# A change to a kernel

A Trainium2 kernel in raw Bass. Each change is traced through the code before it is run; then its result is given, and at the end why.

## The inputs

From the reference program:

~~~python
D_MODEL = 1024
BATCH = 1
SEQ = 1024
DEPTH = 1
DSA_HEADS = D_MODEL // 128
DSA_HEAD_DIM = 64
DSA_LATENT = D_MODEL // 8
IDX_HEADS = 4
IDX_DIM = 32
TOPK_MAX = 256
DIFF_HEADS = D_MODEL // 256
DIFF_QK_DIM = 64
DIFF_V_DIM = 2 * DIFF_QK_DIM
DSA_OUT = DSA_HEADS * DSA_HEAD_DIM
DIFF_OUT = DIFF_HEADS * DIFF_V_DIM
MIX_WIDTH = DSA_OUT + DIFF_OUT
IN_SPLITS = (DSA_HEADS * DSA_HEAD_DIM,
             DSA_LATENT,
             IDX_HEADS * IDX_DIM,
             IDX_DIM,
             IDX_HEADS,
             DIFF_HEADS * 2 * DIFF_QK_DIM,
             DIFF_HEADS * 2 * DIFF_QK_DIM,
             DIFF_HEADS * DIFF_V_DIM)
IN_WIDTH = sum(IN_SPLITS)
Q_BLOCK = 128
N_GROUPS = 4
EXPERTS_PER_GROUP = 8
N_EXPERTS = N_GROUPS * EXPERTS_PER_GROUP
EXPERT_TOPK = 2
D_EXPERT = D_MODEL // 4
EPS = 1e-6
kernel_name = "hybrid_dsa_diffattn_hmoe_block"
_drawn_inputs = setup_inputs
def setup_inputs(seed: int = 0) -> dict:
    key = jax.random.key(seed)
    ks = jax.random.split(key, 26)
    f32 = jnp.float32
    D = D_MODEL
    def nrm(k, shape, std):
        return jax.random.normal(k, shape, f32) * std
    def gain(k, shape):
        return 1.0 + 0.05 * jax.random.normal(k, shape, f32)
    return {
        "x": nrm(ks[0], (BATCH, SEQ, D), 1.0),
        "c": nrm(ks[1], (BATCH, D), 1.0),
        "w_ada": nrm(ks[2], (DEPTH, D, 6 * D), 0.5 * D ** -0.5),
        "b_ada": nrm(ks[3], (DEPTH, 6 * D), 0.02),
        "g_attn": gain(ks[4], (DEPTH, D)),
        "w_in": nrm(ks[5], (DEPTH, D, IN_WIDTH), D ** -0.5),
        "g_kv": gain(ks[6], (DEPTH, DSA_LATENT)),
        "w_uk": nrm(ks[7], (DEPTH, DSA_HEADS, DSA_LATENT, DSA_HEAD_DIM), DSA_LATENT ** -0.5),
        "w_uv": nrm(ks[8], (DEPTH, DSA_HEADS, DSA_LATENT, DSA_HEAD_DIM), DSA_LATENT ** -0.5),
        "lam_q1": nrm(ks[9], (DEPTH, DIFF_QK_DIM), 0.1),
        "lam_k1": nrm(ks[10], (DEPTH, DIFF_QK_DIM), 0.1),
        "lam_q2": nrm(ks[11], (DEPTH, DIFF_QK_DIM), 0.1),
        "lam_k2": nrm(ks[12], (DEPTH, DIFF_QK_DIM), 0.1),
        "g_sub": gain(ks[13], (DEPTH, DIFF_V_DIM)),
        "w_out": nrm(ks[14], (DEPTH, MIX_WIDTH, D), MIX_WIDTH ** -0.5),
        "g_moe": gain(ks[15], (DEPTH, D)),
        "w_group": nrm(ks[16], (DEPTH, D, N_GROUPS), D ** -0.5),
        "b_group": nrm(ks[17], (DEPTH, N_GROUPS), 0.01),
        "w_router": nrm(ks[18], (DEPTH, D, N_EXPERTS), D ** -0.5),
        "b_router": nrm(ks[19], (DEPTH, N_EXPERTS), 0.01),
        "w_gate": nrm(ks[20], (DEPTH, N_EXPERTS, D, D_EXPERT), D ** -0.5),
        "w_up": nrm(ks[21], (DEPTH, N_EXPERTS, D, D_EXPERT), D ** -0.5),
        "w_down": nrm(ks[22], (DEPTH, N_EXPERTS, D_EXPERT, D), D_EXPERT ** -0.5),
        "g_final": gain(ks[23], (D,)),
    }
def setup_inputs(seed=0):
    import zlib
    import numpy as np
    out = dict(_drawn_inputs(seed))
    spreads = {}
    factors = {'g_kv': 7.386,
     'lam_q1': 8.0,
     'lam_k1': 8.0,
     'lam_k2': 43.744,
     'g_sub': 5.134,
     'g_moe': 3.457,
     'b_group': 8.0,
     'b_router': 8.0,
     'lam_q2': 8.0}
    for name, (base, spread) in spreads.items():
        noise = np.random.default_rng([zlib.crc32(name.encode()), seed]).standard_normal(out[name].shape)
        drawn = base * np.exp(spread * noise) if base else spread * noise
        out[name] = __import__('jax').numpy.asarray(drawn.astype(out[name].dtype))
    for name, factor in factors.items():
        out[name] = (out[name] * factor).astype(out[name].dtype)
    return out
~~~

## The kernel

This version passes the check below. Parts that the changes do not touch are left out, as marked.

~~~python
import math
from contextlib import ExitStack
import concourse.bass as bass
from concourse import mybir
F32 = mybir.dt.float32
I32 = mybir.dt.int32
U32 = mybir.dt.uint32
ALU = mybir.AluOpType
ACT = mybir.ActivationFunctionType
AX_X = mybir.AxisListType.X
# ... lines 11 to 17 stand in the diff
    return [(b, min(b + step, t + 1)) for b in range(0, t + 1, step)]
def half_bank(p):
# ... lines 20 to 28 stand in the diff
                 g_sub, w_out, g_moe, w_group, b_group, w_router, b_router, w_gate, w_up, w_down, g_final, out):
    _, S, D = x.shape
    T = S // P
    KC = D // P
    _, NH, LAT, DH = w_uk.shape
    DV = g_sub.shape[1]
# ... lines 35 to 42 left out
    OFF_LAT = NH * DH
    OFF_FQ = OFF_LAT + LAT + IH * ID + ID + IH
    NIDX = OFF_FQ - OFF_LAT
    DIFF = (w_in.shape[2] - OFF_FQ) // 3
    NDIFF = DIFF // DV
    TOPK = min(256, S // 4)
    T0 = TOPK // P
    EPS = 1e-6
    LAM0 = 0.8 - 0.6 * math.exp(0.0)
    NEG = -1e30
    LOW = -3.0e38
# ... lines 54 to 66 left out
    SLABS = [12, 13] + list(range(12)) + [14, 15]
    UNITS = 4
    NA = 2 * UNITS * T
# ... lines 70 to 79 left out
    first_w, at = [], 0
# ... lines 81 to 87 left out
    sc_off, at = {}, 0
    for t in sel_tiles:
        sc_off[t] = at
        at += P * (t + 1)
    SCW = at
    NS = len(sel_tiles)
# ... lines 94 to 99 left out
    with ctx:
        def sb(name, shape, dt=F32):
            return ctx.enter_context(nc.sbuf_tensor(name, shape, dt))
        def sem(name):
            return ctx.enter_context(nc.semaphore(name))
# ... lines 105 to 117 left out
        HT = sb("HT", [P, KC, S])
        QKV = sb("QKV", [P, 6 * 4096])
        X = sb("X", [P, 8192])
        SC = sb("SC", [P, SCW])
        BIAS = sb("BIAS", [P, 3, S])
        R = sb("R", [P, S])
        ident = sb("ident", [P, P])
        ones = sb("ones", [P, P])
        before = sb("before", [P, P])
# ... lines 127 to 139 left out
        gsub = sb("gsub", [P, DV])
        lam2 = sb("lam2", [P, 4])
        wuk = sb("wuk", [P, NH, DH])
        wuv = sb("wuv", [P, NH, DH])
        wgr = sb("wgr", [P, KC, NR])
        bgr = sb("bgr", [P, NR])
        iw = sb("iw", [P, T, IH])
        tk = sb("tk", [P, 6, NS], U32)
        lim = sb("lim", [P, NS])
# ... lines 149 to 156 stand in the diff
        rt = sb("rt", [P, 14, T])
        falling = sb("falling", [P, NE])
        lst = sb("lst", [P, NT], I32)
        slot = sb("slot", [P, 2, T], I32)
# ... lines 161 to 164 left out
        PS = ctx.enter_context(nc.psum_tensor("PS", [P, 8, BANK], F32))
        vrows = BIAS[0:MODC + 2 * KC, 0, 0:P]
        lamv = BIAS[:, 1, 0:4 * QD].rearrange("p (a n) -> p a n", a=4)
        ada = [QKV[:, 4096 * i:4096 * (i + 1)].rearrange("p (j n) -> p j n", j=KC) for i in range(4)]
        WI = QKV[:, 4 * 4096:4 * 4096 + KC * NIDX].rearrange("p (j n) -> p j n", j=KC)
        halfsum = [BIAS[:, i, BANK:2 * BANK] for i in range(2)]
        brow = QKV[0:1, 18720:18720 + 2 * BANK].rearrange("p (a n) -> p a n", a=2)
        mrow = [QKV[0:1, a:a + BANK] for a in (22560, 23072, 23584, 19744)]
        WIK = QKV[:, 5 * 4096:5 * 4096 + KC * P].rearrange("p (j n) -> p j n", j=KC)
        WD = QKV[:, 5 * 4096 + 1024:5 * 4096 + 1024 + KC * (LAT + IH)].rearrange("p (j n) -> p j n", j=KC)
        XT = X[:, :].rearrange("p (t d) -> p t d", t=T)
        iqT = X[:, 0:S]
        ikT = X[:, S:2 * S]
        ckvT, ckv = X[:, 0:S], X[:, 2 * S:3 * S]
        RL = X[:, 3 * S:5 * S].rearrange("p (a n) -> p a n", a=2)
        WS = X[:, 5 * S:7 * S].rearrange("p (a j n) -> p a j n", a=2, j=KC)
        zero_rows = X[:, 7 * S:8 * S]
        k_at = {"dsa": 0, "diff": 4 * 4096}
        q_at = {"dsa": 2 * 4096, "diff": 3 * 4096}
        vd = QKV[:, 4096:2 * 4096].rearrange("p (t n) -> p t n", t=T)
        vf = QKV[:, 5 * 4096:6 * 4096]
        HF = HT[:, :, :].rearrange("p k n -> p (k n)")
        sc_buf = [X[:, 2 * S * n:2 * S * (n + 1)].rearrange("p (m n) -> p m n", m=2) for n in range(4)]
        PT = [a.rearrange("p (g n) -> p g n", g=4) for a in (HF[:, 0:2048], QKV[:, 5 * 4096:5 * 4096 + 2048])]
        osb, osq = HF[:, 2048:2048 + BANK], HF[:, 2048 + BANK:2048 + BANK + P]
        wo = QKV[:, 3 * 4096:5 * 4096].rearrange("p (k n) -> p k n", k=KC)
        mod_rows = [QKV[:, a:a + D] for a in (22528, 23552, 20480, 21504)]
        rows = mod_rows[0:3] + [R[:, :]]
        gmoe = BIAS[:, 0, :]
        h2 = SC[:, 0:2 * D].rearrange("p (a n) -> p a n", a=2)
        h2T = SC[:, 2 * D:4 * D].rearrange("p (a n) -> p a n", a=2)
        junk = BIAS[:, 1, :]
        proj = BIAS[:, 2, :].rearrange("p (a n) -> p a n", a=2)
        def score_bank(i):
            t = tile_at(i)[2]
            return i % 2 if t < 4 else 0
        def score_banks_free(i):
            both_small = i >= 1 and tile_at(i)[2] < 4 and tile_at(i - 1)[2] < 4
# ... lines 203 to 210 stand in the diff
        def dist(t):
            return R[:, S - P * (t + 1):S]
        consts, pchain = sem("consts"), sem("pchain")
# ... lines 214 to 231 left out
        iqk_ps, iqk_sb, lat_ps, lat_sb, lat_sq, lat_rstd, ckv_done = (
            sem(n) for n in ("iqk_ps", "iqk_sb", "lat_ps", "lat_sb", "lat_sq", "lat_rstd", "ckv_done"))
        ckvT_ps, ckvT_sb = sem("ckvT_ps"), sem("ckvT_sb")
# ... lines 235 to 242 stand in the diff
        wo_in, gf_in = sem("wo_in"), sem("gf_in")
        op_ps, x2_done, x2_sq, x2_rstd, h2_done = (
            sem(n) for n in ("op_ps", "x2_done", "x2_sq", "x2_rstd", "h2_done"))
# ... lines 246 to 260 left out
        gu_at = [QKV[:, 6144 * i:6144 * i + 4096] for i in range(4)] + [SC[:, 0:4096]]
        dn_at = [QKV[:, 6144 * i + 4096:6144 * (i + 1)] for i in range(4)]
        dn_at.append(BIAS[:, 0:2, :].rearrange("p a n -> p (a n)"))
# ... lines 264 to 289 left out
        def gate_up_load(sp, e, b):
            for dst, src in ((gu_at[b][:, 0:2048], wg_d), (gu_at[b][:, 2048:4096], wu_d)):
                sp.dma_start(dst, src[bass.ds(e, 1)].rearrange("o p n -> (o p) n")).then_inc(gu_in[b], 16)
# ... lines 293 to 300 left out
        def _(sp):
# ... lines 302 to 311 left out
            def b_load(r):
                sp.dma_start(brow[:, r % 2, :], b_ada[:, BANK * (4 + r):BANK * (5 + r)]).then_inc(b_in[r % 2], 16)
            def slab_load(i):
                at = P * SLABS[i] + (OFF_FQ - NH * DH if SLABS[i] >= 4 else 0)
                if i >= 2:
                    sp.wait_ge(pj_ps, 2 * (i - 1))
                sp.dma_start(WS[:, i % 2], win_d[:, :, at:at + P]).then_inc(ws_in[i % 2], 16)
# ... lines 319 to 326 left out
            for r in range(NROW):
# ... lines 328 to 332 left out
                sp.dma_start(mod_dram[:, BANK * r:BANK * (r + 1)], mrow[r % 4]).then_inc(row_out[r % 4], 16)
# ... lines 334 to 344 left out
            sp.wait_ge(qk_done, NA)
# ... lines 346 to 348 left out
            sp.wait_ge(pv_done, GROUPS[NA // 2])
            sp.dma_start(mod_rows[0], mod_dram[:, 0:D].partition_broadcast(P).rearrange("p o n -> p (o n)")
                         ).then_inc(vec_in, 16)
            sp.wait_ge(pv_done, GROUPS[NA])
# ... lines 353 to 428 left out
        def _(pool):
# ... lines 430 to 434 left out
            pool.affine_select(out=ident[:, :], in_=ident[:, :], compare_op=ALU.not_equal, fill=1.0, base=0,
                               pattern=[[-1, P]], channel_multiplier=1).then_inc(consts, 1)
            pool.memset(ones[:, :], 1.0).then_inc(consts, 1)
            pool.affine_select(out=before[:, :], in_=before[:, :], compare_op=ALU.is_ge, fill=0.0, base=-1,
                               pattern=[[1, P]], channel_multiplier=-1).then_inc(consts, 1)
            pool.memset(neghalf[:, :], -0.5).then_inc(consts, 1)
            pool.memset(part32[:, :], 1.0 / 32).then_inc(consts, 1)
            pool.iota(iota_p[:, :], pattern=[[1, P]], base=0, channel_multiplier=0,
                      allow_small_or_imprecise_dtypes=True).then_inc(consts, 1)
            pool.iota(iota_t[:, :], pattern=[[1, NT]], base=0, channel_multiplier=0,
                      allow_small_or_imprecise_dtypes=True).then_inc(consts, 1)
            pool.iota(tok[:, :], pattern=[[P, T]], base=0, channel_multiplier=1,
                      allow_small_or_imprecise_dtypes=True).then_inc(consts, 1)
            link(pool.iota(R[:, :], pattern=[[1, S]], base=P - S, channel_multiplier=-1,
                           allow_small_or_imprecise_dtypes=True))
            pool.affine_select(out=R[:, :], in_=R[:, :], compare_op=ALU.is_ge, fill=NEG, base=S - P,
                               pattern=[[-1, S]], channel_multiplier=1).then_inc(consts, 1)
            def rstd(col, n, width, scale=1.0):
                link(pool.tensor_scalar(ss[:, col:col + n], ss[:, col:col + n], 1.0 / width, EPS, ALU.mult, ALU.add))
# ... lines 454 to 482 left out
            for i, t in enumerate(sel_tiles):
                pool.wait_ge(ix_acc, IH * (i + 1))
# ... lines 485 to 507 stand in the diff
                sc = SC[:, sc_off[t]:sc_off[t] + w]
                above, _, run = (a[:, 0:w] for a in sel_tmp[i % 2])
                pool.wait_ge(sel_kept, i + 1)
# ... lines 511 to 533 stand in the diff
            link(pool.tensor_scalar(rows[2], rows[2], 1.0, None, ALU.add))
            pool.wait_ge(gmoe_in, 16)
            pool.tensor_tensor(rows[2], rows[2], gmoe, ALU.mult).then_inc(rows_done, 1)
# ... lines 537 to 583 left out
        def _(act):
            act.dma_start(gkv[:, :], g_kv.partition_broadcast(P).rearrange("p o n -> p (o n)")).then_inc(small_in, 16)
            act.dma_start(gsub[:, :], g_sub.partition_broadcast(P).rearrange("p o n -> p (o n)")).then_inc(small_in, 16)
# ... lines 587 to 594 left out
            act.activation(cexp[:, :], cols[:, MODC:MODC + KC], ACT.Exp, scale=-1.0).then_inc(cexp_done, 1)
            for t in range(T):
# ... lines 597 to 599 left out
                act.activation(BIAS[:, 2, :], XT[:, t, :], ACT.Square, accum_out=ss[:, t:t + 1]).then_inc(sq_done, 1)
            act.dma_start(wuk[:, :, :], w_uk[0].rearrange("h c d -> c h d")).then_inc(small_in, 16)
            act.dma_start(wuv[:, :, :], w_uv[0].rearrange("h c d -> c h d")).then_inc(small_in, 16)
            for g in range(2 * KC):
                half, j = g // KC, g % KC
                act.wait_ge(xt_ps, g + 1)
                act.activation(HT[:, j, BANK * half:BANK * (half + 1)], PS[:, g % 4, :], ACT.Copy).then_inc(xt_act, 1)
            act.wait_ge(xt_act, 2 * KC)
            act.wait_ge(mod_done, 2)
            for j in aff_on_act:
                act.activation(HT[:, j, :], HT[:, j, :], ACT.Identity, bias=mod[:, j:j + 1], scale=sc1[:, j:j + 1]
                               ).then_inc(aff_act, 1)
            act.wait_ge(lam_ready, 2)
            act.activation(lam2[:, 2:4], lam2[:, 0:2], ACT.Exp).then_inc(lam_exp, 1)
            for n in range(4):
                act.wait_ge(iqk_ps, n + 1)
                act.activation((iqT if n < 2 else ikT)[:, BANK * (n % 2):BANK * (n % 2 + 1)], PS[:, n, :], ACT.Copy
                               ).then_inc(iqk_sb, 1)
            for t in range(T):
# ... lines 619 to 621 left out
                act.activation(BIAS[:, 2, 0:LAT], X[:, 2 * S + LAT * t:2 * S + LAT * (t + 1)], ACT.Square,
                               accum_out=ss[:, T + t:T + t + 1]).then_inc(lat_sq, 1)
            for n in range(IH * NS):
# ... lines 625 to 628 left out
                act.activation(RL[:, n % 2, 0:P * (t + 1)],
                               PS[:, 2 * (n % 2):2 * (n % 2) + 2, :].rearrange("p a n -> p (a n)")[:, 0:P * (t + 1)],
                               ACT.Relu, scale=ID ** -0.5).then_inc(ix_relu, 1)
            def keep_projected(p):
                slab = SLABS[p // 2]
                if slab == 8:
                    for i in range(4):
# ... lines 636 to 643 stand in the diff
                act.activation(dst, PS[:, 4 + n % 2, :], ACT.Copy).then_inc(kv_sb, 1)
            for p in range(4):
                keep_projected(p)
            act.wait_ge(ix_acc, IH * NS)
            act.wait_ge(ix_mask, NS)
            for step in range(32):
                act.wait_ge(trial_set, step + 1)
                for k in range(ONACT):
# ... lines 652 to 656 left out
                    act.activation(RL[:, n % 2, 0:w], SC[:, sc_off[t]:sc_off[t] + w], ACT.Sign,
                                   bias=tk[:, 4, i:i + 1].bitcast(F32), scale=-1.0, accum_out=cnt[:, 0, i:i + 1]
                                   ).then_inc(act_counted, 1)
                if step == 0:
                    for r in range(4, NROW):
                        act.wait_ge(arow_ps, r + 1)
                        act.wait_ge(row_out[r % 4], 16)
                        act.activation(mrow[r % 4], PS[0:1, 6 + r % 2, :], ACT.Copy).then_inc(arow_sb, 1)
                if step == 2:
                    for n in range(2):
                        act.wait_ge(ckvT_ps, n + 1)
                        act.activation(ckvT[:, BANK * n:BANK * (n + 1)], PS[:, 4 + n, :], ACT.Copy
# ... lines 669 to 677 left out
                    if 6 <= p < KV + 6:
                        keep_kv(p - 6)
            def exp(i, m):
# ... lines 681 to 687 stand in the diff
                act.wait_ge(tr_done, g + 1)
                if g >= 4:
                    act.wait_ge(pv_done, g - 3)
                act.activation(turned_at(i)[:, g % 4, 0:w], PS[:, 4 + g % 2, 0:w], ACT.Copy).then_inc(pt_act, 1)
            def square(h):
# ... lines 693 to 695 left out
                for k in range(4):
                    if h or k:
                        act.wait_ge(o_square, 4 * h + k)
                    act.activation(osq, PS[:, 6 + h % 2, P * k:P * (k + 1)], ACT.Square,
# ... lines 700 to 711 stand in the diff
            for i in range(NA):
                n = len(groups_of(i))
                for j in range(min(n, 2)):
                    if not on_dve(GROUPS[i] + j):
                        keep_turned(i, j)
                if 7 <= i < NA // 2 + 4 and i % 4 == 3:
                    copy_out((i - 7) // 4)
                elif i > NA // 2 and i % 4 == 0:
                    copy_half((i - NA // 2) // 4 - 1)
                for j in range(2, n):
                    if not on_dve(GROUPS[i] + j):
                        keep_turned(i, j)
                    if i + 3 < NA and j < 4:
                        exp(i + 3, j - 2)
                if i + 3 < NA:
                    for m in range(max(n - 2, 0), 2):
                        exp(i + 3, m)
                if 4 <= i <= NA // 2 and i % 4 == 0:
                    square(i // 4 - 1)
            copy_half(NA // 8 - 1)
            for t in range(T + 1):
                if t < T:
# ... lines 734 to 736 left out
                    act.activation(junk, XT[:, t, :], ACT.Square, accum_out=ss[:, 2 * T + t:2 * T + t + 1]
# ... lines 738 to 749 left out
            def ev_t(e, b):
# ... lines 751 to 753 left out
                act.activation(hgT[b], PS[:, 0:2, :].rearrange("p a n -> p (a n)"), ACT.Copy).then_inc(t_sb, 1)
# ... lines 755 to 759 left out
            def ev_h(e, b):
# ... lines 761 to 763 left out
                act.activation(hidT[b], PS[:, 4 + 3 * b, 0:DE], ACT.Copy).then_inc(ht_sb, 1)
# ... lines 765 to 784 left out
            for t in range(T):
# ... lines 786 to 788 left out
                act.activation(HF[:, 0:D], XT[:, t, :], ACT.Square, accum_out=ss[:, 3 * T + t:3 * T + t + 1]
                               ).then_inc(fin_sq, 1)
        @block.vector
        def _(dve):
            link = Chain(dve, dchain)
# ... lines 794 to 796 left out
            dve.wait_ge(cexp_done, 1)
            link(dve.tensor_scalar(cexp[:, :], cexp[:, :], 1.0, None, ALU.add))
# ... lines 799 to 804 stand in the diff
                dve.tensor_scalar(XT[:, t, :], XT[:, t, :], ss[:, t:t + 1], None, ALU.mult).then_inc(xn_done, 1)
            def ada_sums(b, count):
# ... lines 807 to 828 left out
            for j in range(KC):
                if j not in aff_on_act:
                    dve.tensor_scalar(HT[:, j, :], HT[:, j, :], sc1[:, j:j + 1], mod[:, j:j + 1], ALU.mult, ALU.add
# ... lines 832 to 834 left out
                ada_sums(r, acc_rows)
            dve.wait_ge(small_in, 16 * 10)
# ... lines 837 to 843 stand in the diff
            for r in range(4):
                keep_row(r)
# ... lines 846 to 851 left out
            for n in range(IH * NS):
                t, h = sel_tiles[n // IH], n % IH
                w = P * (t + 1)
                dst = SC[:, sc_off[t]:sc_off[t] + w]
# ... lines 856 to 870 left out
            for i, t in enumerate(sel_tiles):
                w = P * (t + 1)
                dve.memset(lim[:, i:i + 1], float(w - TOPK if i < ONDVE else w - 2 * TOPK + 1)).then_inc(dchain, 1)
            link.n += NS
            dve.wait_ge(ix_mask, NS)
# ... lines 876 to 882 left out
            for step in range(32):
                link(dve.tensor_tensor(trial, u_, bit, ALU.bitwise_or))
                threshold(trial, trial_set, step + 1)
                for i, t in enumerate(sel_tiles[:ONDVE]):
                    w = P * (t + 1)
                    if i >= 3:
                        dve.wait_ge(dchain, link.n + i - 2)
                    dve.tensor_scalar(BIAS[:, i % 3, 0:w], SC[:, sc_off[t]:sc_off[t] + w],
                                      thr.bitcast(F32)[:, i:i + 1], 0.0, ALU.is_lt, ALU.add,
                                      accum_out=cnt[:, 0, i:i + 1]).then_inc(dchain, 1)
                link.n += ONDVE
                dve.tensor_scalar(bit, bit, 1, None, ALU.logical_shift_right).then_inc(dchain, 1)
                link.n += 1
                dve.wait_ge(dchain, link.n)
# ... lines 897 to 900 left out
            for k in range(ONACT):
                i, t = ONDVE + k, sel_tiles[ONDVE + k]
                w = P * (t + 1)
                dve.tensor_scalar(BIAS[:, k, 0:w], SC[:, sc_off[t]:sc_off[t] + w], thr.bitcast(F32)[:, i:i + 1], 0.0,
                                  ALU.is_gt, ALU.add, accum_out=cnt[:, 0, i:i + 1]).then_inc(dchain, 1)
# ... lines 906 to 908 left out
            for a, b, op in ((lo, 0xFFFF, ALU.bitwise_and), (hi, 16, ALU.logical_shift_right)):
                dve.tensor_scalar(a, ua, b, None, op).then_inc(dchain, 1)
            link.n += 2
            dve.wait_ge(dchain, link.n)
# ... lines 913 to 918 left out
            link(dve.tensor_scalar(keep[:, ONDVE:NS], cnt[:, 0, ONDVE:NS], float(TOPK), None, ALU.is_ge))
            link(dve.copy_predicated(ua, keep[:, ONDVE:NS], nxt))
# ... lines 921 to 925 left out
            for i, t in enumerate(sel_tiles):
                w = P * (t + 1)
                sc = SC[:, sc_off[t]:sc_off[t] + w]
                above, on, run = (a[:, 0:w] for a in sel_tmp[i % 2])
                th = thr.bitcast(F32)[:, i:i + 1]
                if i >= 2:
                    dve.wait_ge(sel_done, i - 1)
                dve.tensor_scalar(above, sc, th, 0.0, ALU.is_gt, ALU.add, accum_out=cnt[:, 1, i:i + 1]
                                  ).then_inc(dchain, 1)
                link.n += 1
                link(dve.tensor_scalar(on, sc, th, None, ALU.is_equal))
                dve.tensor_scalar(cnt[:, 1, i:i + 1], cnt[:, 1, i:i + 1], -1.0, float(TOPK), ALU.mult, ALU.add
                                  ).then_inc(dchain, 1)
                link.n += 1
                link(dve.tensor_tensor_scan(run, dist(t), on, 0.0, ALU.max, ALU.add))
# ... lines 941 to 971 stand in the diff
                g, (b0, b1) = GROUPS[i] + j, groups_of(i)[j]
                w = P * (b1 - b0) * (1 if i < NA // 2 else 2)
# ... lines 974 to 977 left out
            def sub_norm(h):
# ... lines 979 to 981 left out
                for k in range(4):
                    dve.scalar_tensor_tensor(out=osb[:, P * k:P * (k + 1)], in0=PS[:, 6 + h % 2, P * k:P * (k + 1)],
                                             scalar=orstd[:, h % 2, k:k + 1], in1=gsub[:, :], op0=ALU.mult,
                                             op1=ALU.mult).then_inc(o_done, 1)
            dve.wait_ge(sel_done, NS)
# ... lines 987 to 992 left out
            for i in range(NA):
                n = len(groups_of(i))
# ... lines 995 to 1092 left out
            dve.tensor_tensor(flat(ri), rank, flat(carry), ALU.add).then_inc(dchain, 1)
# ... lines 1094 to 1101 left out
            dve.tensor_scalar(cap, place, float(FIXED + WIDE), 64.0, ALU.is_lt, ALU.mult).then_inc(dchain, 1)
            dve.scalar_tensor_tensor(out=base, in0=place, scalar=float(FIXED + WIDE), in1=place, op0=ALU.min,
                                     op1=ALU.add).then_inc(dchain, 1)
            link.n += 2
            dve.wait_ge(dchain, link.base + link.n)
            dve.tensor_scalar(cap, cap, 64.0, None, ALU.add).then_inc(dchain, 1)
            dve.tensor_scalar(base, base, 64.0, None, ALU.mult).then_inc(dchain, 1)
            link.n += 2
            dve.wait_ge(dchain, link.base + link.n)
            dve.tensor_tensor(flat(past).rearrange("p (t e) -> p t e", t=T), ri, by_expert(cap), ALU.is_ge
                              ).then_inc(dchain, 1)
            dve.scalar_tensor_tensor(out=ni, in0=count, scalar=float(P - 1), in1=cap, op0=ALU.add, op1=ALU.subtract
                                     ).then_inc(dchain, 1)
            link.n += 2
            dve.tensor_tensor(ri, ri, by_expert(base), ALU.add).then_inc(dchain, 1)
            link.n += 1
            dve.wait_ge(dchain, link.base + link.n)
# ... lines 1119 to 1122 left out
            dve.tensor_tensor(ov_base, ov_end, n_ov, ALU.subtract).then_inc(dchain, 1)
            dve.scalar_tensor_tensor(out=jump, in0=cap, scalar=float(-BODY * P), in1=base, op0=ALU.add, op1=ALU.add
                                     ).then_inc(dchain, 1)
            link.n += 2
            dve.wait_ge(dchain, link.base + link.n)
# ... lines 1128 to 1131 left out
            for k, t_ in enumerate((tmp, em)):
                dve.tensor_tensor(t_, ri, pick[k], ALU.mult).then_inc(dchain, 1)
                link.n += 1
            dve.wait_ge(dchain, link.base + link.n)
            for k, t_ in enumerate((tmp, em)):
                dve.tensor_reduce(place_k[:, k, :], t_, AX_X, ALU.add).then_inc(dchain, 1)
                link.n += 1
            dve.wait_ge(dchain, link.base + link.n)
            link(dve.tensor_copy(slot[:, :, :], place_k))
            dve.tensor_scalar(tile_int, slot[:, :, :], 7, None, ALU.arith_shift_right).then_inc(dchain, 1)
            dve.tensor_scalar(row_int, slot[:, :, :], P - 1, None, ALU.bitwise_and).then_inc(dchain, 1)
            link.n += 2
            dve.wait_ge(dchain, link.base + link.n)
            dve.tensor_copy(rt[:, 7:9, :], tile_int).then_inc(dchain, 1)
            dve.tensor_copy(rt[:, 9:11, :], row_int).then_inc(dchain, 1)
            link.n += 2
            dve.wait_ge(dchain, link.base + link.n)
# ... lines 1149 to 1214 left out
            for t in range(T):
                dve.wait_ge(fin_rstd, 1 if t < T // 2 else t // 2)
                dve.scalar_tensor_tensor(out=XT[:, t, :], in0=XT[:, t, :], scalar=ss[:, 3 * T + t:3 * T + t + 1],
                                         in1=gfin, op0=ALU.mult, op1=ALU.mult).then_inc(fin_done, 1)
        @block.tensor
        def _(pe):
            pe.wait_ge(consts, 9)
            pe.wait_ge(vec_in, 16 * 3)
            nv = MODC + 2 * KC
            pe.transpose(PS[:, 6, 0:nv], vrows, ident[0:nv, 0:nv]).then_inc(cols_ps, 1)
            def turn_x(half):
                pe.wait_ge(xn_done, 4 * half + 4)
                for j in range(KC):
# ... lines 1228 to 1258 left out
            for n in range(4):
                if n == 2:
                    pe.wait_ge(wcopy, 4)
                for j in range(KC):
                    if n == 0 and j in aff_on_act:
                        pe.wait_ge(aff_act, aff_on_act.index(j) + 1)
                    elif n == 0:
                        pe.wait_ge(aff_dve, j + 1 - sum(a < j for a in aff_on_act))
# ... lines 1267 to 1338 left out
            def keys_values(n):
# ... lines 1340 to 1343 left out
                if n < 2 * UNITS:
                    pe.matmul(PS[:, 4 + n % 2, :], wuk[:, n // 2 * 2:n // 2 * 2 + 2, :].rearrange("p h d -> p (h d)"),
                              ckvT[:, BANK * (n % 2):BANK * (n % 2 + 1)], start=True, stop=True).then_inc(kv_ps, 1)
# ... lines 1347 to 1350 left out
            for p in range(4, HALVES):
# ... lines 1352 to 1354 left out
                if p >= 8:
                    pe.wait_ge(pj_sb, p - 3)
                elif p == 4:
                    pe.wait_ge(ix_relu, IH * NS)
                (project if SLABS[p // 2] < 12 else project_rows)(b, p % 2)
                if p == 4:
                    pe.wait_ge(pj_sb, 4)
# ... lines 1362 to 1366 left out
            pe.wait_ge(kv_sb, 2 * UNITS + T)
            pe.wait_ge(pj_sb, 32)
            def qk(i):
                kind, u, t = tile_at(i)
                w, n = P * (t + 1), score_bank(i)
                if i >= 1:
                    pe.wait_ge(max_done, score_banks_free(i))
                for c0 in range(0, w, BANK):
                    c1 = min(c0 + BANK, w)
                    for m in range(2):
                        rows_m = slice(DH * m, DH * (m + 1))
                        q0, k0 = q_at[kind] + S * u + P * t, k_at[kind] + S * u
                        end = pe.matmul(PS[:, 2 * m + n + c0 // BANK, 0:c1 - c0], QKV[rows_m, q0:q0 + P],
                                         QKV[rows_m, k0 + c0:k0 + c1], start=True, stop=True)
                        if c1 == w:
                            end.then_inc(qk_done, 1)
# ... lines 1383 to 1387 left out
            def turn(i, j):
                g, (b0, b1) = GROUPS[i] + j, groups_of(i)[j]
                pe.wait_ge(probs_done, probs_ready(i))
                if g >= 2:
                    kept(g - 2)
                for m in range(1 if i < NA // 2 else 2):
                    for b in range(b0, b1):
                        c0 = P * (b - b0 + m * (b1 - b0))
                        end = pe.transpose(PS[:, 4 + g % 2, c0:c0 + P], sc_buf[i % 4][:, m, P * b:P * (b + 1)],
                                            ident[:, :])
                end.then_inc(tr_done, 1)
# ... lines 1399 to 1406 stand in the diff
                        pe.wait_ge(half_copied, h - NA // 8 - 1)
                kept(g)
                for b in range(b0, b1):
                    if kind == "diff":
                        end = pe.matmul(PS[:, 6 + h % 2, slot], turned_at(i)[:, g % 4, P * (b - b0):P * (b - b0 + 1)],
                                         vf[:, u * S + P * b:u * S + P * (b + 1)], start=(b == 0), stop=(b == t))
                        continue
                    for m in range(2):
                        c0, v0 = P * (b - b0 + m * (b1 - b0)), DH * (2 * u + m)
                        end = pe.matmul(PS[DH * m:DH * (m + 1), 6 + h % 2, slot],
                                         vd[:, b, v0:v0 + DH], turned_at(i)[:, g % 4, c0:c0 + P], start=(b == 0), stop=(b == t))
# ... lines 1418 to 1425 left out
            for i in range(NA):
                n = len(groups_of(i))
                for j in range(min(n, 2)):
                    turn(i, j)
                if i + 3 < NA:
# ... lines 1431 to 1437 left out
            pe.wait_ge(half_copied, NA // 8)
# ... lines 1439 to 1551 left out
def kernel(**inputs):
# ... lines 1553 to 1558 left out
    for name in _INS:
        a = _np.ascontiguousarray(inputs[name])
        arrays[f"in_{name}_dram"] = a
        args.append(nc.dram_tensor(f"in_{name}_dram", a.shape, _mybir.dt.from_np(a.dtype), kind="ExternalInput").ap())
    shape = inputs["x"].shape
    args.append(nc.dram_tensor("out_0_dram", shape, _mybir.dt.float32, kind="ExternalOutput").ap())
# ... lines 1565 to 1567 left out
~~~

## The check

Each version is built for the chip and then run in the instruction-level simulator with its race detector on. The run must end, and the outputs must be finite and agree with the reference within bounds. A version can fail by a data race, a semaphore race, a deadlock, NaN or inf, wrong values, a read of memory that it has not written, or a refusal by the build. The simulator fills memory that was never written with NaN and refuses most reads of bytes that still belong to an earlier tile. The race detector takes semaphore waits and drains, with what follows from them, as order. Queue order serves between TensorE's matmuls and transposes, except in the row-tile case below; on another engine it does not order a compute instruction's write after an earlier compute instruction's read, whatever the distance. It also counts as data races, when nothing orders them, two engines on one PSUM bank and 32-partition quadrant, reads included; two matmuls from different row tiles of one tiling mode into one bank and quadrant; and two Pool instructions in which different Q7 cores both read or both write the same 16 partitions, the cores being counted from each operand's start partition. A wait on an engine's compute instruction covers its earlier compute instructions. Most reads of SBUF or PSUM bytes last written under another tensor's name are refused, padding included.

## Change 1, to the kernel above

~~~diff
--- before.py
+++ after.py
@@ -11,7 +11,7 @@
 P = 128
 BANK = 512
 def tile_at(i):
-    return ("diff", "dsa")[i // 32], i // 8 % 4, 7 - i % 8
+    return ("diff", "dsa")[i // 32], i % 4, 7 - i // 4 % 8
 def groups_of(i):
     kind, _, t = tile_at(i)
     step = 4 if kind == "diff" else 2
@@ -20,9 +20,17 @@
     return 4 + p if p < 4 else p % 4
 def behind(p):
     return 3 + 9 * (p - 4) // 5 if p >= 4 else -1
-FIRST_SPARSE = sum(len(groups_of(i)) for i in range(32))
+def third_groups():
+    g, out = 0, []
+    for i in range(64):
+        n = len(groups_of(i))
+        if i >= 32 and n >= 3:
+            out.append(g + 2)
+        g += n
+    return out
+THIRD = third_groups()
 def on_dve(g):
-    return g >= FIRST_SPARSE and (g - FIRST_SPARSE) % 3 == 2
+    return g in THIRD
 def kept_by_dve(g):
     return sum(on_dve(k) for k in range(g + 1))
 def hybrid_layer(nc, x, c, w_ada, b_ada, g_attn, w_in, g_kv, w_uk, w_uv, lam_q1, lam_k1, lam_q2, lam_k2,
@@ -149,8 +157,10 @@
         up = sb("up", [P, 8, ONACT], U32)
         cnt = sb("cnt", [P, 2, NS])
         nmx = sb("nmx", [P, 4, 2])
-        rs = sb("rs", [P, 4, 2])
+        rs = sb("rs", [P, NA, 2])
         rin = sb("rin", [P, 4, 2])
+        floor = sb("floor", [P, 2, 4])
+        qscale = sb("qscale", [P, UNITS])
         oss = sb("oss", [P, 2, 4])
         orstd = sb("orstd", [P, 2, 4])
         logits = sb("logits", [P, T, NR])
@@ -203,8 +213,9 @@
             return 2 * (i - 1) if both_small else 2 * i
         def probs_ready(i):
             return i + 1 if i < NA // 2 else NA // 2 + 2 * (i + 1 - NA // 2)
-        def bias_slot(i, m):
-            return i // T % 2 if i < NA // 2 else (2 * (i - NA // 2) + m + 2) % 3
+        def slope_power(i, m):
+            kind, u, _ = tile_at(i)
+            return 8 * (u + 1) // NDIFF if kind == "diff" else 8 * (2 * u + m + 1) // NH
         def turned_at(i):
             return PT[0] if i < NA // 2 else PT[1]
         sel_tmp = [[BIAS[:, i, :] for i in range(3)], [X[:, S * i:S * (i + 1)] for i in (2, 3, 4)]]
@@ -235,8 +246,8 @@
         ix_ps, ix_relu, ix_acc, ix_mask = sem("ix_ps"), sem("ix_relu"), sem("ix_acc"), sem("ix_mask")
         kv_ps, kv_sb, pj_ps, pj_sb = sem("kv_ps"), sem("kv_sb"), sem("pj_ps"), sem("pj_sb")
         dchain, sel_done = sem("dchain"), sem("sel_done")
-        qk_done, bias_diff, bias_dsa, max_done, exp_done, probs_done = (
-            sem(n) for n in ("qk_done", "bias_diff", "bias_dsa", "max_done", "exp_done", "probs_done"))
+        qk_done, max_done, exp_done, probs_done = (
+            sem(n) for n in ("qk_done", "max_done", "exp_done", "probs_done"))
         tr_done, pt_act, pt_dve, pv_done = (sem(n) for n in ("tr_done", "pt_act", "pt_dve", "pv_done"))
         o_square, o_rstd, o_done, ot_done, ot_copied, half_copied = (
             sem(n) for n in ("o_square", "o_rstd", "o_done", "ot_done", "ot_copied", "half_copied"))
@@ -485,23 +496,16 @@
                 diag = SC[:, sc_off[t] + P * t:sc_off[t] + P * (t + 1)]
                 pool.affine_select(out=diag, in_=diag, compare_op=ALU.is_ge, fill=LOW, base=0,
                                    pattern=[[-1, P]], channel_multiplier=1).then_inc(ix_mask, 1)
-            def diff_bias(u):
-                pool.tensor_scalar(BIAS[:, u % 2, :], R[:, :], 2.0 ** (-8 * (u + 1) / NDIFF), 0.0, ALU.mult, ALU.add
-                                   ).then_inc(bias_diff, 1)
-            def dsa_bias(j):
-                i, m = NA // 2 + j // 2, j % 2
-                _, u, t = tile_at(i)
-                w = P * (t + 1)
-                src = SC[:, sc_off[t]:sc_off[t] + w] if t >= T0 else dist(t)
-                pool.wait_ge(max_done, NA + j - 2 if j >= 2 else 2 * T * (UNITS - 1))
-                pool.tensor_scalar(BIAS[:, bias_slot(i, m), 0:w], src, 2.0 ** (-8 * (2 * u + m + 1) / NH), 0.0,
-                                   ALU.mult, ALU.add).then_inc(bias_dsa, 1)
             def o_scale(h):
                 b = h % 2
+                pool.wait_ge(exp_done, 8 * h + 8)
+                first = rs[:, 4 * h:4 * h + 4, 0]
+                link(pool.tensor_tensor(floor[:, b, :], first, first, ALU.mult))
+                link(pool.tensor_scalar(floor[:, b, :], floor[:, b, :], EPS * DV, None, ALU.mult))
                 pool.wait_ge(o_square, 4 * (h + 1))
                 if h >= 2:
                     pool.wait_ge(o_done, 4 * (h - 1))
-                link(pool.tensor_scalar(orstd[:, b, :], oss[:, b, :], 1.0 / DV, EPS, ALU.mult, ALU.add))
+                link(pool.tensor_tensor(orstd[:, b, :], oss[:, b, :], floor[:, b, :], ALU.add))
                 pool.tensor_tensor(orstd[:, b, :], orstd[:, b, :], neghalf[:, 0:4], ALU.pow).then_inc(o_rstd, 1)
             for i, t in enumerate(sel_tiles):
                 w = P * (t + 1)
@@ -511,23 +515,8 @@
                 link(pool.tensor_tensor(run, run, above, ALU.add))
                 link(pool.tensor_scalar(run, run, -1.0, -NEG, ALU.add, ALU.mult))
                 pool.tensor_tensor(sc, run, dist(t), ALU.add).then_inc(sel_done, 1)
-            pool.wait_ge(sel_done, NS)
-            diff_bias(0)
-            diff_bias(1)
-            for h in range(NA // 8 - 1):
+            for h in range(NA // 8):
                 o_scale(h)
-                if h in (0, 2):
-                    u = 2 + h // 2
-                    pool.wait_ge(max_done, 2 * T * (u - 1))
-                    diff_bias(u)
-                if h == 5:
-                    dsa_bias(0)
-                    dsa_bias(1)
-            for j in range(2, 8):
-                dsa_bias(j)
-            o_scale(NA // 8 - 1)
-            for j in range(8, NA):
-                dsa_bias(j)
             pool.wait_ge(mod_rows_in, 48)
             pool.wait_ge(max_done, 2 * NA)
             pool.tensor_copy(R[:, :], mod_rows[3]).then_inc(rows_done, 1)
@@ -636,8 +625,11 @@
                         act.wait_ge(row_out[i], 4 * NROW)
                 at = 2 * 4096 + 2 * BANK * slab + BANK * (p % 2)
                 act.wait_ge(pj_ps, p + 1)
-                act.activation(QKV[:, at:at + BANK], PS[:, half_bank(p), :], ACT.Copy, scale=DH ** -0.5 if slab < 8 else 1.0
-                               ).then_inc(pj_sb, 1)
+                if slab < UNITS:
+                    scale = qscale[:, slab:slab + 1]
+                else:
+                    scale = DH ** -0.5 * 2.0 ** (8 * (slab - UNITS + 1) // NDIFF) if slab < 2 * UNITS else 1.0
+                act.activation(QKV[:, at:at + BANK], PS[:, half_bank(p), :], ACT.Copy, scale=scale).then_inc(pj_sb, 1)
             def keep_kv(n):
                 dst = QKV[:, k_at["dsa"] + BANK * n:k_at["dsa"] + BANK * (n + 1)] if n < 2 * UNITS else vd[:, n - 2 * UNITS, :]
                 act.wait_ge(kv_ps, n + 1)
@@ -681,7 +673,7 @@
                 sc = sc_buf[i % 4][:, m, 0:P * (tile_at(i)[2] + 1)]
                 act.wait_ge(max_done, 2 * i + m + 1)
                 act.activation(sc, sc, ACT.Exp, bias=nmx[:, i % 4, m:m + 1], scale=-1.0,
-                               accum_out=rs[:, i % 4, m:m + 1]).then_inc(exp_done, 1)
+                               accum_out=rs[:, i, m:m + 1]).then_inc(exp_done, 1)
             def keep_turned(i, j):
                 g, (b0, b1) = GROUPS[i] + j, groups_of(i)[j]
                 w = P * (b1 - b0) * (1 if i < NA // 2 else 2)
@@ -700,12 +692,14 @@
                                    accum_out=oss[:, h % 2, k:k + 1]).then_inc(o_square, 1)
             def copy_out(h):
                 act.wait_ge(ot_done, h + 1)
-                act.activation(HT[:, UNITS + h // 2, BANK * (1 - h % 2):BANK * (2 - h % 2)], PS[:, 6 + h % 2, :], ACT.Copy
-                               ).then_inc(ot_copied, 1)
+                t = T - 1 - h
+                act.activation(HT[:, UNITS:2 * UNITS, P * t:P * (t + 1)],
+                               PS[:, 6 + h % 2, :].rearrange("p (u n) -> p u n", u=UNITS), ACT.Copy).then_inc(ot_copied, 1)
             def copy_half(h):
                 act.wait_ge(pv_done, GROUPS[NA // 2 + 4 * h + 4])
-                act.activation(HT[:, h // 2, BANK * (1 - h % 2):BANK * (2 - h % 2)], PS[:, 6 + h % 2, :], ACT.Copy
-                               ).then_inc(half_copied, 1)
+                t = T - 1 - h
+                act.activation(HT[:, 0:UNITS, P * t:P * (t + 1)],
+                               PS[:, 6 + h % 2, :].rearrange("p (u n) -> p u n", u=UNITS), ACT.Copy).then_inc(half_copied, 1)
             for i in range(3):
                 for m in range(2):
                     exp(i, m)
@@ -799,6 +793,11 @@
             link(dve.reciprocal(cexp[:, :], cexp[:, :]))
             link(dve.tensor_tensor(cact[:, :], cexp[:, :], cols[:, MODC:MODC + KC], ALU.mult))
             dve.tensor_copy(cact32[:, :, :], cact[:, :].unsqueeze(2).to_broadcast([P, KC, 32])).then_inc(cact_done, 1)
+            for u in range(UNITS):
+                for m in range(2):
+                    dve.memset(qscale[DH * m:DH * (m + 1), u:u + 1], DH ** -0.5 * 2.0 ** (8 * (2 * u + m + 1) // NH)
+                               ).then_inc(dchain, 1)
+            link.n += 2 * UNITS
             link(dve.tensor_scalar(cols[:, KC:2 * KC], cols[:, KC:2 * KC], 1.0, None, ALU.add))
             for t in range(T):
                 dve.wait_ge(rstd_done, t // (T // 2) + 1)
@@ -837,7 +836,7 @@
             for i in range(2):
                 dve.tensor_tensor_reduce(lamv[:, 2 * i, :], lamv[:, 2 * i, :], lamv[:, 2 * i + 1, :], 1.0, 0.0,
                                          ALU.mult, ALU.add, lam2[:, i:i + 1]).then_inc(lam_ready, 1)
-            link(dve.tensor_scalar(gsub[:, :], gsub[:, :], 1.0 - LAM0, None, ALU.mult))
+            link(dve.tensor_scalar(gsub[:, :], gsub[:, :], (1.0 - LAM0) * DV ** 0.5, None, ALU.mult))
             dve.wait_ge(lam_exp, 1)
             link(dve.tensor_tensor(lam2[:, 0:1], lam2[:, 3:4], lam2[:, 2:3], ALU.subtract))
             link(dve.tensor_scalar(lam2[:, 0:1], lam2[:, 0:1], -LAM0, None, ALU.add))
@@ -941,31 +940,28 @@
                 dve.scalar_tensor_tensor(out=run, in0=run, scalar=cnt[:, 1, i:i + 1], in1=on, op0=ALU.is_le,
                                          op1=ALU.mult).then_inc(sel_kept, 1)
             def score(i, m):
-                w, n = P * (tile_at(i)[2] + 1), score_bank(i)
+                t = tile_at(i)[2]
+                w, n = P * (t + 1), score_bank(i)
+                away = SC[:, sc_off[t]:sc_off[t] + w] if i >= NA // 2 and t >= T0 else dist(t)
                 dve.wait_ge(qk_done, 2 * i + m + 1)
-                if i < NA // 2:
-                    dve.wait_ge(bias_diff, i // T + 1)
-                else:
-                    dve.wait_ge(bias_dsa, 2 * (i - NA // 2) + m + 1)
                 if i >= 4:
                     dve.wait_ge(tr_done, GROUPS[i - 3])
-                c0 = S - w if i < NA // 2 else 0
                 dve.tensor_tensor_reduce(
                     sc_buf[i % 4][:, m, 0:w], PS[:, 2 * m:2 * m + 2, :].rearrange("p a n -> p (a n)")[:, BANK * n:BANK * n + w],
-                    BIAS[:, bias_slot(i, m), c0:c0 + w], -1.0, 3.0e38, ALU.add, ALU.min, nmx[:, i % 4, m:m + 1]
+                    away, -2.0 ** -slope_power(i, m), 3.0e38, ALU.add, ALU.min, nmx[:, i % 4, m:m + 1]
                 ).then_inc(max_done, 1)
             def normalize(i):
                 w, r = P * (tile_at(i)[2] + 1), i % 4
                 p0, p1 = (sc_buf[i % 4][:, m, 0:w] for m in range(2))
                 dve.wait_ge(exp_done, 2 * i + 2)
-                link(dve.reciprocal(rin[:, r, :], rs[:, r, :]))
                 if i >= NA // 2:
+                    link(dve.reciprocal(rin[:, r, :], rs[:, i, :]))
                     dve.tensor_scalar(p0, p0, rin[:, r, 0:1], None, ALU.mult).then_inc(probs_done, 1)
                     dve.tensor_scalar(p1, p1, rin[:, r, 1:2], None, ALU.mult).then_inc(probs_done, 1)
                     return
-                dve.tensor_scalar(rin[:, r, 1:2], rin[:, r, 1:2], lam2[:, 0:1], None, ALU.mult).then_inc(dchain, 1)
-                link.n += 1
-                link(dve.tensor_scalar(p0, p0, rin[:, r, 0:1], None, ALU.mult))
+                link(dve.reciprocal(rin[:, r, 1:2], rs[:, i, 1:2]))
+                link(dve.scalar_tensor_tensor(out=rin[:, r, 1:2], in0=rs[:, i, 0:1], scalar=lam2[:, 0:1],
+                                              in1=rin[:, r, 1:2], op0=ALU.mult, op1=ALU.mult))
                 dve.scalar_tensor_tensor(out=p0, in0=p1, scalar=rin[:, r, 1:2], in1=p0, op0=ALU.mult, op1=ALU.add
                                          ).then_inc(probs_done, 1)
             def keep_turned(i, j):
@@ -1399,8 +1395,8 @@
             def pv(i, j):
                 g, (b0, b1) = GROUPS[i] + j, groups_of(i)[j]
                 kind, u, t = tile_at(i)
-                h, slot = i // 4, slice(P * (t % 4), P * (t % 4 + 1))
-                if j == 0 and t % 4 == 3 and h >= 2:
+                h, slot = i // 4, slice(P * u, P * (u + 1))
+                if j == 0 and i % 4 == 0 and h >= 2:
                     if h < NA // 8 + 2:
                         pe.wait_ge(ot_copied, h - 1)
                     else:
~~~

### Trace

1. Hunks in order.
- `tile_at`: unit `i % 4`, row tile `7 - i // 4 % 8`.
- `on_dve`: now membership in `THIRD`.
- `rs` grows to [P,64,2]; `floor` and `qscale` are new.
- `bias_slot` becomes `slope_power`; semaphores `bias_diff` and `bias_dsa` go.
- Pool: bias builders removed; `o_scale` computes `floor` and waits on `exp_done`.
- `keep_projected`: scales carry powers of two.
- `exp` accumulates into `rs[:, i, m]`.
- `copy_out` and `copy_half` write four HT chunks by 128 columns.
- DVE: memsets of `qscale`, a new gsub factor, `score` reads R or SC directly, `normalize` leaves p0 unnormalized for diff.
- `pv`: slot by u, bank wait on `i % 4 == 0`.

2. Are the slopes right? `slope_power` gives 2,4,6,8 for diff (NDIFF 4) and 2u+m+1, 1..8, for dsa. Slabs 4..7 sit at 12288 + 1024*(slab-4), the diff queries, scaled by 2^(2(slab-3)), matching u = slab-4. Slabs 0..3 use `qscale`, with 2^(2u+m+1) on partitions 64m..64m+63, the rows that `qk` takes for map m. The old call with scale -1.0 gave the negated sum, so scale multiplies the whole `ADD`. Now -2^-s*(2^s*qk + away) = -(qk + 2^-s*away), the old value. A masked entry is about 1e30*2^-8 = 4e27, still positive and never the minimum. Powers of two are exact.

3. Who writes `qscale` before Act reads it? Eight DVE memsets, partitions 0 and 64, cover all [128,4]. They raise `dchain` by 8, `link.n += 8` matches, and the next `link` follows. Act reads after `pj_ps`, and it passed `xt_ps`, which PE raised after `xn_done`, a later DVE increment. That covers the memsets. Act takes a per-partition scale operand according to the Trainium skill's "ScalarE: Activation LUTs" page; the `Copy` function with a pointer scale has no printed precedent here, leaving a small builder risk.

4. Are R and SC ordered for direct reads? DVE already reads `dist(t)` in the scan, after Pool's R. SC is final at `sel_done`, and `dve.wait_ge(sel_done, NS)` precedes the tile loop. Pool overwrites R only after `max_done >= 2 * NA` = 128, all scores. The h2 view of SC is written after output projection, which follows `half_copied`, `pv_done`, `probs_done`, `exp_done` and `max_done`. Only one operand is in PSUM. BIAS loses readers, and its last selection reads are covered by `sel_done`.

5. Is the norm algebra right? p0 + p1*(lam*rs0/rs1) = rs0*o. Then oss = rs0^2*sum(o^2), floor = rs0^2*EPS*DV, and the power -0.5 of their sum times DV^0.5 gives the rms norm. gsub carries that factor. For h=0, `rs[:, 0:4, 0]` needs tiles 0..3, and `exp_done >= 8` covers them; h=7 needs tiles 28..31, and 64 covers them. Slot k = u = i%4 in `oss`, `pv` and `floor` alike. `floor` is chained by `link`, with the last read linked before the next write. `rs` is written once per (i,m), so no later exp overwrites Pool's operand. `rin` rewrite at i: `score(i)` waited `tr_done` at GROUPS[i-3], which follows `probs_done` of i-4. Does rs0 (at most 1024) overflow the square? It adds up to 1e6 to a value the passing code holds; lam's actual size is not printed, so a small doubt stays.

6. PT[1] lies in vf columns 0:2048, units 0 and 1, which the old order had finished early. Now units 0 and 1 are read until i=28 and i=29. Does a write arrive early? Diff groups: 16 tiles*2 + 16*1 = 48. Tile 28 is group 44, tile 29 group 45. Act's keep of group 48 writes columns 0:512 and waits `pv_done >= 45`: group 44 is done. Group 49 writes 512:1024, unit 0 blocks 4..7, read long before. Group 50 writes 1024:1536 over unit 1 block 0, read by group 45; the same g-3 wait would be 47, which covers it. Group 50 is on DVE, and its waits are left out; the slot-reuse wait has the same need. Group 51 waits 48. Units 2 and 3 lie at 2048 and up, overwritten by `mod_rows[0]` only after `pv_done >= 48`.

7. Copies into HT. `copy_half(0)` has t=7, columns 896:1024 of chunks 0..3, after `copy_out(7)` at i=35. It touches PT[0] (chunks 0,1), with all diff pv done through `pv_done`. Chunk 2 holds osb at 0:512 and osq at 512:640. `copy_half(3)` (512:640) and 4..7 (0:512) follow `ot_done >= 8`, hence every square, sub_norm and transpose. `copy_out` touches only chunks 4..7. Source [P,4,128] matches destination [P,4,128], chunk u for unit u, columns P*t with t = 7-h. Correct.

8. PSUM banks. O bank is 6+h%2, h = i//4 of one row tile; the wait fires at i%4==0, as t%4==3 did. Accumulation groups run tile after tile in disjoint columns, and the two dsa maps write different quadrants. The Trainium skill's "PSUM — Partial Sum Buffer" page says a first matmul clears bits, not data, so finished slots survive. `score_bank` is small for i 16..31 and 48..63; at i=17 the wait is 2*16=32, tiles through 15, which used both banks. At i=32 the wait is 64. Closed.

9. Counts. `THIRD` has one group at j=2 for each dsa tile with t>=4, 16 entries, first at 50. Act skips exactly those through `on_dve`, and `kept_by_dve` derives from it. DVE's loop and `kept` are left out; the old modulo pattern met j=0..3 as well, so nothing printed is tied to the old positions. `o_scale`'s new `exp_done` wait precedes an `o_square` wait that already needs the same exps, so no cycle is added. Waits on the removed semaphores go with their increments.

10. Space: about 528 bytes per partition more. The listed large tensors sum to 197120 bytes, but the full total cannot be formed.

11. Weighing: no fault found. The riskiest new access is the PT[1] write over vf of unit 1, closed for Act by `pv_done, g - 3`, with DVE's copy unseen. The forecast is a pass, with residual doubt on hidden DVE waits.

Verdict before the run: it passes the check (chance of passing: 86 in 100).

### Result

The version passed the check. It also gave the right result on a Trainium2 chip.

## Why change 1 passed

A near version failed with a data race:

~~~text
RaceCondition: Serialization hazard (Pool instruction with Q7 core 4 writing SBUF partitions 64-79 then Pool instruction with Q7 core 0 writing SBUF partitions 64-79): the earlier instruction is Pool instruction #11 and engine Pool is only synchronized with Pool instructions through #6 when the current instruction issues; two Q7 cores both reading, or both writing, the same 16 SBUF partitions at the same time can corrupt data and hang the Pool engine (seen on trn2 hardware). Make the Pool engine wait for the earlier instruction's completion before it issues the current one.
Earlier instruction:
[cut]
~~~

From that version to this one:

~~~diff
--- before.py
+++ after.py
@@ -450,8 +450,4 @@
                                pattern=[[1, P]], channel_multiplier=-1).then_inc(consts, 1)
             pool.memset(neghalf[:, :], -0.5).then_inc(consts, 1)
-            for u in range(UNITS):
-                for m in range(2):
-                    pool.memset(qscale[DH * m:DH * (m + 1), u:u + 1], DH ** -0.5 * 2.0 ** (8 * (2 * u + m + 1) // NH)
-                                ).then_inc(consts, 1)
             pool.memset(part32[:, :], 1.0 / 32).then_inc(consts, 1)
             pool.iota(iota_p[:, :], pattern=[[1, P]], base=0, channel_multiplier=0,
@@ -798,4 +794,9 @@
             link(dve.tensor_tensor(cact[:, :], cexp[:, :], cols[:, MODC:MODC + KC], ALU.mult))
             dve.tensor_copy(cact32[:, :, :], cact[:, :].unsqueeze(2).to_broadcast([P, KC, 32])).then_inc(cact_done, 1)
+            for u in range(UNITS):
+                for m in range(2):
+                    dve.memset(qscale[DH * m:DH * (m + 1), u:u + 1], DH ** -0.5 * 2.0 ** (8 * (2 * u + m + 1) // NH)
+                               ).then_inc(dchain, 1)
+            link.n += 2 * UNITS
             link(dve.tensor_scalar(cols[:, KC:2 * KC], cols[:, KC:2 * KC], 1.0, None, ALU.add))
             for t in range(T):
@@ -1214,5 +1215,5 @@
         @block.tensor
         def _(pe):
-            pe.wait_ge(consts, 17)
+            pe.wait_ge(consts, 9)
             pe.wait_ge(vec_in, 16 * 3)
             nv = MODC + 2 * KC
~~~

Each unit of `qscale` needs two values: one on partitions 0-63 and one on 64-127. The change fills them with `dve.memset(qscale[DH * m:DH * (m + 1), u:u + 1], ...)`, and half of these writes start at partition 64.

The near version issued the same writes as `pool.memset`, straight after the `neghalf` memset. In a Pool compute instruction the Q7 cores are counted from the operand's start partition. A write starting at 0 over all partitions gives 64-79 to core 4, while a write starting at 64 gives them to core 0. The message reports exactly this pair, core 4 then core 0, with Pool synchronized only through #6. The later instruction is likely the first `m = 1` memset and #11 likely the `neghalf` memset; the text that would name them is cut. The deciding rule comes from the message: without a wait for the earlier completion, two cores may not both write the same 16 partitions.

VectorE has no Q7 cores, so moving the writes removes the pair. `link.n += 2 * UNITS` matches eight `dchain` increments, and PE's `consts` wait falls from 17 to 9. The Act read follows the memsets through a later DVE increment: `turn_x` waits on `xn_done` before it raises `xt_ps`, and Act waits on `xt_ps` before `keep_projected`. The pass confirms this version in the simulator, and the reported correct chip result covers the chip.

The trace in hindsight. The forecast was right. Step 3 decided it for `qscale` by tracing the memsets to the Act read, but it never asked why DVE rather than Pool issues the writes that start at partition 64, which is where the near version broke.

Step 5 is false in "It adds up to 1e6": `rs0` multiplies the output, so the sum of squares grows by a factor of up to 1024² = 1048576.

Step 6 is false in "Units 2 and 3 lie at 2048 and up, overwritten by `mod_rows[0]`": that view is 22528:23552, unit 2 only. Unit 3 is `mod_rows[1]`, whose load is left out.

Group 50's DVE copy in step 6 and the loops in step 9 rested on left-out lines. The pass settles these, the pointer scale with `Copy`, the space total and overflow on these inputs.

To carry over. When a small constant is filled by partition halves, check the issuing engine. On Pool, a write starting at partition 64 after a full-height write needs a wait that covers the earlier one's completion, or an explicit drain, because different Q7 cores serve the same 16 partitions.
